# A change to a kernel

A Trainium2 kernel in raw Bass. Each change is traced through the code before it is run; then its result is given, and at the end why.

## The inputs

From the reference program:

~~~python
D_MODEL = 1024
BATCH = 1
SEQ = 1024
DEPTH = 1
DEC_BATCH = 8
DEC_SEQ = 4
PAST_LEN = 4096
PAGE_SIZE = 128
A_HEADS = 8
A_KDIM = 128
A_VDIM = D_MODEL // A_HEADS
A_KW = A_HEADS * A_KDIM
A_VW = A_HEADS * A_VDIM
A_CHUNK = 64
B_QHEADS = 16
B_KVHEADS = 2
B_HDIM = 64
B_GROUP = B_QHEADS // B_KVHEADS
B_QW = B_QHEADS * B_HDIM
B_KVW = B_KVHEADS * B_HDIM
WINDOW = 128
EPS = 1e-6
NEG = -1e30
SPLITS = (A_KW, A_KW, A_VW, A_VW, B_QW, B_KVW, B_KVW, B_QW, D_MODEL, D_MODEL)
IN_COLS = A_KW + A_KW + A_VW + A_VW + B_QW + B_KVW + B_KVW + B_QW + D_MODEL + D_MODEL
kernel_name = "hgrn2_swa_sink_gated_hybrid_step"
_drawn_inputs = setup_inputs
def setup_inputs(seed: int = 0) -> dict:
    key = jax.random.key(seed)
    ks = jax.random.split(key, 16)
    L = min(WINDOW, PAST_LEN)
    f32 = jnp.float32
    return {
        "x_prompt": jax.random.normal(ks[0], (BATCH, SEQ, D_MODEL), f32),
        "x_sample": jax.random.normal(ks[1], (DEC_BATCH, DEC_SEQ, D_MODEL), f32),
        "state_hgrn": 0.5 * jax.random.normal(ks[2], (DEPTH, DEC_BATCH, A_HEADS, A_KDIM, A_VDIM), f32),
        "cache_k": jax.random.normal(ks[3], (DEPTH, DEC_BATCH, L, B_KVHEADS, B_HDIM), f32),
        "cache_v": jax.random.normal(ks[4], (DEPTH, DEC_BATCH, L, B_KVHEADS, B_HDIM), f32),
        "norm_in": 1.0 + 0.02 * jax.random.normal(ks[5], (DEPTH, D_MODEL), f32),
        "w_in": jax.random.normal(ks[6], (DEPTH, D_MODEL, IN_COLS), f32) * D_MODEL ** -0.5,
        "lb_logits": 0.5 * jax.random.normal(ks[7], (DEPTH + 1, A_KW), f32),
        "a_gnorm": 1.0 + 0.02 * jax.random.normal(ks[8], (DEPTH, A_VDIM), f32),
        "b_sinks": 0.5 * jax.random.normal(ks[9], (DEPTH, B_QHEADS), f32),
        "w_pa": jax.random.normal(ks[10], (DEPTH, A_VW, D_MODEL), f32) * A_VW ** -0.5,
        "w_pb": jax.random.normal(ks[11], (DEPTH, B_QW, D_MODEL), f32) * B_QW ** -0.5,
        "w_out": jax.random.normal(ks[12], (DEPTH, D_MODEL, D_MODEL), f32) * D_MODEL ** -0.5,
        "norm_final": 1.0 + 0.02 * jax.random.normal(ks[13], (D_MODEL,), f32),
    }
def setup_inputs(seed=0):
    import zlib
    import numpy as np
    out = dict(_drawn_inputs(seed))
    spreads = {}
    factors = {'a_gnorm': 22.662, 'b_sinks': 200.0, 'norm_final': 20.54, 'w_pb': 4.859}
    for name, (base, spread) in spreads.items():
        noise = np.random.default_rng([zlib.crc32(name.encode()), seed]).standard_normal(out[name].shape)
        drawn = base * np.exp(spread * noise) if base else spread * noise
        out[name] = __import__('jax').numpy.asarray(drawn.astype(out[name].dtype))
    for name, factor in factors.items():
        out[name] = (out[name] * factor).astype(out[name].dtype)
    return out
~~~

## The kernel

This version passes the check below. Parts that the changes do not touch are left out, as marked.

~~~python
from contextlib import ExitStack
import concourse.bass as bass
from concourse import mybir
F32 = mybir.dt.float32
F32R = mybir.dt.float32r
I32 = mybir.dt.int32
ALU = mybir.AluOpType
ACT = mybir.ActivationFunctionType
P = 128
D = 1024
KT = D // P
SEQ = 1024
NB, DEC = 8, 4
NS = NB * DEC
T = SEQ + NS
NC = SEQ // P
SLOTS = 3
W = T // SLOTS
HEADS = 8
QH, HD = 16, 64
EPS = 1e-6
QU = 4
OFFSET = -1e33
CLAMP = 85.0
OFF = dict(q=0, f=1024, i=2048, z=3072, qb=4096, kb=5120, vb=5248, zb=5376, ga=6400, gb=7424)
class Steps:
    def __init__(self, order):
        self.base, self.names, self.now, total = {}, {}, {}, 0
        for phase, names, rounds, skip in order:
            assert len(set(names)) == len(names), phase
            self.base[phase], self.names[phase], self.now[phase] = total - skip, names, skip
            total += len(names) * rounds - skip
    def at(self, where, step):
        phase, i = where
        return i * len(self.names[phase]) + (self.base[phase] + self.names[phase].index(step) + 1)
    def tick(self, where, step):
        phase = where[0]
        want = self.names[phase][self.now[phase] % len(self.names[phase])]
        assert want == step, f"{phase}: {step} stands where {want} is due"
        self.now[phase] += 1
        return 1
class Blocks:
    def __init__(self, first, per, i):
        self.first, self.per, self.i = first, per, i
    def __call__(self, k):
        return (self.i * self.per + (self.first + k), (self.first + k) % 2,
                self.i * (self.per // 2) + (self.first + k) // 2)
def hybrid_step(nc, x_prompt, x_sample, state_hgrn, cache_k, cache_v, norm_in, w_in, lb_logits, a_gnorm,
                b_sinks, w_pa, w_pb, w_out, norm_final, c_ident, c_causal, c_causal_s, c_batch,
                c_dist, c_slopes, c_bias_s,
                y_prompt, y_sample, st_prompt, ck_prompt, cv_prompt, st_sample, ck_sample, cv_sample):
    per_tile = [f"{s}{t}" for t in range(NC + 1) for s in ("ss", "ln", "rstd", "hi_a", "hi_b")]
    next_head = lambda s: [s + "0", s + "1", s + "2"]
    turn_order = ["t0", "t1", "t2"] + [x for n in range(8) for x in ([f"o{n}"] + ([f"t{n + 3}"] if n < 5 else []))]
    tiles8 = lambda s: [f"{s}{n}" for n in range(8)]
    units = lambda s, k, n=QU: [f"{s}{u}" for u in range(n * k, n * (k + 1))]
    quarters = range(2 * NC // QU)
    exps = [x for k in quarters for x in [f"es0_{k}", f"es1_{k}"] + units("p", k)]
    softmax = (["b0", "b1", "sk", "qs"] + [x for k in quarters for x in units("t", k) + [f"nm0_{k}", f"nm1_{k}"]] + ["zs"]
               + [x for k in quarters for x in [f"dn{k}", f"rd{k}"] + units("n", k)])
    norms = ["rl0", "rl1", "rls", "rx"]
    exponentials = ["v0", "ebl", "ebs", "xkD", "v1", "x64", "x32", "v2", "xdq", "xdk", "xqI"]
    turned = ["vt0", "vt1", "vts"]
    act = Steps([
        ("pro", ["lb0", "lb1"] + per_tile + next_head("sf") + ["lnf"] + next_head("sigq") + next_head("sigz"), 1, 0),
        ("head", norms + exponentials + turned + next_head("sf")
         + ["lnf", "sigq0", "sq0", "sq1", "sqs", "sigq1", "sigq2"] + next_head("sigz"), HEADS - 1, len(norms)),
        ("last", norms + exponentials + turned + ["sq0", "sq1", "sqs", "fl0", "fl1", "fls", "fx"], 1, 0),
        ("split_a", tiles8("h"), 1, 0),
        ("pa", next_head("sg"), HEADS, 0),
        ("kv", next_head("k") + next_head("v") + ["vt0", "vts", "kt", "ks"] + next_head("q") + next_head("sigz"), 1, 0),
# ... lines 72 to 78 left out
    ])
    exponents = ["kf", "scan", "kDa", "kDs", "a64q", "a64k", "a32q", "a32k", "cs", "css", "xa", "xas", "xc"]
    products = ["kD", "m64q", "m64k", "m32q", "m32k", "dqm", "dkm", "qIm", "kt0", "kt1", "kts"]
    chain = [f"s{c}" for c in range(1, NC + 1)]
    dve = Steps([
        ("pro", ["par", "lbm", "lbd0", "lbd1", "lbs", "lbr", "lb", "oml", "noml", "ones"]
         + [f"{s}{t}" for t in range(NC + 1) for s in ("xn", "lo_a", "lo_b")] + ["att0", "atts0", "reset", "reset_p", "reset_s"] + exponents + next_head("q") + next_head("z"), 1, 0),
        ("head", ["ha"] + products + chain + ["att0", "att1", "atts"] + exponents + ["q0", "gate0", "gate1", "gates", "q1",
                  "so0", "so1", "q2", "z0", "z1", "z2"], HEADS - 1, 1),
        ("last", ["ha"] + products + chain + ["att0", "att1", "atts", "gate0", "gate1", "gates", "so0", "so1", "hal"], 1, 0),
        ("split_a", tiles8("l"), 1, 0),
        ("pa", next_head("m"), HEADS, 0),
        ("kv", ["sel0", "sel1", "vt1"] + next_head("z"), 1, 0),
# ... lines 92 to 119 left out
    with ctx:
        def sb(name, shape, dt=F32, where=ctx):
            return where.enter_context(nc.sbuf_tensor(name, shape, dt))
        def sem(name):
            return ctx.enter_context(nc.semaphore(name))
        pj = [ctx.enter_context(nc.psum_tensor(f"pj{g}", [P, 512], F32)) for g in range(SLOTS)]
        ps_a, ps_b, ps_c, ps_d, ps_e = [ctx.enter_context(nc.psum_tensor(f"ps_{n}", [P, 512], F32)) for n in "abcde"]
        xn_h = sb("xn_h", [P, KT, T], F32R)
        xn_l = sb("xn_l", [P, KT, T], F32R)
# ... lines 129 to 138 left out
        rstd = sb("rstd", [P, 2, NC + 1])
        eps = sb("eps", [P, 1])
# ... lines 141 to 151 left out
        area = ExitStack()
# ... lines 153 to 167 left out
        S = sb("S", [P, NC, P], where=area)
# ... lines 169 to 171 left out
        E = sb("E", [P, NC + NB], where=area)
        cs = sb("cs", [P, 32 + NB], where=area)
        reset = sb("reset", [P, T], mybir.dt.bfloat16, where=area)
# ... lines 175 to 178 left out
        area = ExitStack()
# ... lines 180 to 183 left out
        area = ExitStack()
# ... lines 185 to 190 left out
        PT = sb("PT", [P, 3, 4, P], where=swa)
        k_out = sb("k_out", [P, 2, P], where=swa)
        dist = sb("dist", [P, 2 * P], where=swa)
        bias = sb("bias", [P, 2, 2 * P], where=swa)
# ... lines 195 to 218 left out
        area = ExitStack()
        wo_h = [sb("wo_h0", [P, KT, 512], F32R, where=area)]
        wo_l = [sb("wo_l0", [P, KT, 512], F32R, where=area)]
        sb("wo_pad", [P, HEADS * T - 2 * KT * 512], where=area)
        wo_h += [sb("wo_h1", [P, KT, 512], F32R, where=area)]
        wo_l += [sb("wo_l1", [P, KT, 512], F32R, where=area)]
        area.close()
        area = ExitStack()
        x_t = [sb(f"x_t{n}", [P, D], where=area) for n in range(3)]
        x_sq = sb("x_sq", [P, D], where=area)
        x_n = [sb(f"x_n{n}", [P, D], where=area) for n in range(2)]
        g_row = sb("g_row", [P, D], where=area)
        rows = sb("rows", [32, P], where=area)
        area.close()
        act_done, dve_done, pe_done, pool_done = sem("act_done"), sem("dve_done"), sem("pe_done"), sem("pool_done")
        w_loaded = [sem("w_loaded0"), sem("w_loaded1")]
        w_hi_ready, w_lo_ready, slot_done = sem("w_hi_ready"), sem("w_lo_ready"), sem("slot_done")
        x_loaded = [sem(f"x_loaded{n}") for n in range(3)]
        consts_loaded, g_loaded, masks_loaded = sem("consts_loaded"), sem("g_loaded"), sem("masks_loaded")
        s0_loaded, s0_stored, sp_stored = sem("s0_loaded"), sem("s0_stored"), sem("sp_stored")
        slopes_loaded, caches_loaded, bias_s_loaded = sem("slopes_loaded"), sem("caches_loaded"), sem("bias_s_loaded")
        caches_stored, wo_loaded, wo_hi_ready, wo_lo_ready = sem("caches_stored"), sem("wo_loaded"), sem("wo_hi_ready"), sem("wo_lo_ready")
        g_fin_loaded = sem("g_fin_loaded")
        xo_loaded = [sem(f"xo_loaded{n}") for n in range(3)]
# ... lines 243 to 246 left out
        GA, KV, QZ, GB, PB, END = 32, 48, 50, 66, 74, 82
# ... lines 248 to 256 left out
        half = lambda g: slice(g * 512, (g + 1) * 512)
        by_head = lambda a, k: a.rearrange("p (k n h) -> p k h n", h=2, n=QU // 2)[:, k, :, :]
        now_of = lambda i: ("last", 0) if is_last(i) else ("head", i)
        prev_of = lambda i: ("pro", 0) if is_first(i) else ("head", i - 1)
        is_first = lambda i: isinstance(i, int) and i == 0
        is_last = lambda i: isinstance(i, int) and i == HEADS - 1
        head_blocks = lambda i: Blocks(3, 4, i)
        block = ctx.enter_context(nc.Block())
        @block.sync
        def _(sp):
            def load(B, src, col):
                n, p, _ = B
                if not (isinstance(n, int) and n < 2):
                    sp.wait_ge(w_lo_ready, n - 1)
                for r in range(2):
                    sp.dma_start(w_raw[p][:, 4 * r:4 * r + 4, :], src[:, 4 * r:4 * r + 4, bass.ds(col, P)]).then_inc(w_loaded[p], 16)
            sp.dma_start(ident[:], c_ident).then_inc(consts_loaded, 16)
            sp.dma_start(rows[0:16, :], lb_logits.rearrange("l (h p) -> (l h) p", p=P)).then_inc(consts_loaded, 16)
            sp.dma_start(rows[16:17, :], a_gnorm).then_inc(consts_loaded, 16)
            sp.dma_start(g_row[:], norm_in.to_broadcast([P, D])).then_inc(g_loaded, 16)
            for t in range(3):
                sp.dma_start(x_t[t][:], x_prompt[0, t * P:(t + 1) * P, :]).then_inc(x_loaded[t], 16)
            pro = Blocks(0, 1, 0)
            load(pro(0), w_in_v, OFF["f"])
            load(pro(1), w_in_v, OFF["q"])
            for t in range(3, NC + 1):
                sp.wait_ge(dve_done, dve.at(("pro", 0), f"xn{t - 3}"))
                if t < NC:
                    sp.dma_start(x_t[t % 3][:], x_prompt[0, t * P:(t + 1) * P, :]).then_inc(x_loaded[t % 3], 16)
                else:
                    sp.dma_start(x_t[t % 3][0:NS, :], x_sample.rearrange("b t d -> (b t) d")).then_inc(x_loaded[t % 3], 16)
            load(pro(2), w_in_v, OFF["z"])
            sp.wait_ge(pe_done, pe.at(("pro", 0), f"xb{NC}"))
            sp.dma_start(causal[:], c_causal).then_inc(masks_loaded, 16)
            sp.dma_start(causal_s[:], c_causal_s).then_inc(masks_loaded, 16)
            sp.dma_start(batch_m[:], c_batch).then_inc(masks_loaded, 16)
            def head(i):
                B = head_blocks(i)
# ... lines 295 to 316 left out
            with nc.sync.Fori(0, HEADS - 1) as j:
                B = Blocks(GA, 2, j)
# ... lines 319 to 328 left out
            def load_pair(B, off, m):
                n, p, _ = B
                sp.wait_ge(w_lo_ready, n - 1)
                for r in range(2):
                    sp.dma_start(w_raw[p][:, :, r * HD:(r + 1) * HD],
                                 w_in_v[:, :, bass.ds(m * HD + (off + r * QH // 2 * HD), HD)]).then_inc(w_loaded[p], 16)
# ... lines 335 to 348 left out
            with nc.sync.Fori(0, HEADS - 1) as m:
                B = Blocks(QZ, 2, m)
# ... lines 351 to 360 left out
            def load_pb(B, col):
                n, p, _ = B
                sp.wait_ge(w_lo_ready, n - 1)
                for r in range(2):
                    sp.dma_start(w_raw[p][r * HD:(r + 1) * HD, :, :], w_pb_v[r, :, :, bass.ds(col, P)]).then_inc(w_loaded[p], 16)
            with nc.sync.Fori(0, 3) as j:
                B = Blocks(GB, 2, j)
# ... lines 368 to 372 left out
            def load_wo(c):
                if isinstance(c, int) and c == 0:
                    sp.wait_ge(dve_done, dve.at(("swa_s", 0), "h"))
                else:
                    sp.wait_ge(wo_lo_ready, c)
                sp.dma_start(wo_raw[:], w_out_v[:, :, bass.ds(c * P, P)]).then_inc(wo_loaded, 16)
            load_wo(0)
            with nc.sync.Fori(0, 3) as j:
                B = Blocks(PB, 2, j)
                load_pb(B(2), j * (2 * P) + 2 * P)
                load_pb(B(3), j * (2 * P) + 3 * P)
                load_wo(j + 1)
            for c in range(4, 8):
                load_wo(c)
            sp.wait_ge(dve_done, dve.at(("split_m", 0), "l7"))
            sp.dma_start(g_fin[:], norm_final.rearrange("(o d) -> o d", o=1).to_broadcast([P, D])).then_inc(g_fin_loaded, 16)
            def token_rows(prompt, sample, t):
                return prompt[0, t * P:(t + 1) * P, :] if t < NC else sample.rearrange("b t d -> (b t) d")
            def load_x(t):
                r = P if t < NC else NS
                sp.dma_start(x_o[t % 3][0:r, :], token_rows(x_prompt, x_sample, t)).then_inc(xo_loaded[t % 3], 16)
            for t in range(3):
                load_x(t)
            for t in range(NC + 1):
                r = P if t < NC else NS
                sp.wait_ge(dve_done, dve.at(("out", 0), f"yn{t}"))
                sp.dma_start(token_rows(y_prompt, y_sample, t), y_o[t % 3][0:r, :]).then_inc(y_stored[t % 3], 16)
                if t + 3 < NC + 1:
                    load_x(t + 3)
# ... lines 402 to 407 left out
        def _(g):
            def split_lo(B):
                n, p, _ = B
                g.wait_ge(w_hi_ready, n + 1)
                g.tensor_tensor(w_l[p][:], w_raw[p][:], w_h[p][:].bitcast(F32), ALU.subtract).then_inc(w_lo_ready, 1)
            pro = Blocks(0, 1, 0)
            g.memset(eps[:], EPS).then_inc(pool_done, pool.tick(("pro", 0), "z"))
            for n in range(3):
                split_lo(pro(n))
# ... lines 417 to 437 left out
            with nc.gpsimd.Fori(0, HEADS) as j:
                B = Blocks(GA, 2, j)
# ... lines 440 to 445 left out
            with nc.gpsimd.Fori(0, HEADS - 1) as m:
                B = Blocks(QZ, 2, m)
                split_lo(B(4))
                split_lo(B(5))
            with nc.gpsimd.Fori(0, 4) as j:
                B = Blocks(GB, 2, j)
                split_lo(B(2))
                split_lo(B(3))
            def wo_split_lo(c, half_, at):
                g.wait_ge(wo_hi_ready, c + 1)
                g.tensor_tensor(wo_l[half_][:, :, at], wo_raw[:], wo_h[half_][:, :, at].bitcast(F32), ALU.subtract).then_inc(wo_lo_ready, 1)
            for j in range(4):
                if j < 3:
# ... lines 459 to 464 left out
        def _(a):
            pr = ("pro", 0)
            nc.scalar.preload_act_table_set("natural_log_exp_and_others")
            def split_hi(B):
                n, p, h = B
                a.wait_ge(w_loaded[p], h * 32 + 32)
                if not (isinstance(n, int) and n < 2):
                    a.wait_ge(slot_done, n * 3 - 3)
                a.activation(w_h[p][:], w_raw[p][:], ACT.Copy).then_inc(w_hi_ready, 1)
            a.wait_ge(dve_done, dve.at(pr, "lbd1"))
            a.activation(lbt[:, 0, :], lbt[:, 0, :], ACT.Exp).then_inc(act_done, act.tick(pr, "lb0"))
            a.activation(lbt[:, 1, :], lbt[:, 1, :], ACT.Exp).then_inc(act_done, act.tick(pr, "lb1"))
            a.wait_ge(pool_done, pool.at(pr, "z"))
            pro = Blocks(0, 1, 0)
            split_hi(pro(0))
            split_hi(pro(1))
            for t in range(NC + 1):
                r = P if t < NC else NS
                a.wait_ge(x_loaded[t % 3], 16 * (t // 3 + 1))
                if t:
                    a.wait_ge(act_done, act.at(pr, f"ss{t - 1}"))
                a.activation(x_sq[0:r], x_t[t % 3][0:r, :], ACT.Square, accum_out=rstd[0:r, 0, t:t + 1]).then_inc(act_done, act.tick(pr, f"ss{t}"))
                a.wait_ge(act_done, act.at(pr, f"ss{t}"))
                a.activation(rstd[0:r, 0, t:t + 1], rstd[0:r, 0, t:t + 1], ACT.Ln, scale=1.0 / D, bias=eps[0:r]).then_inc(act_done, act.tick(pr, f"ln{t}"))
                a.wait_ge(act_done, act.at(pr, f"ln{t}"))
                a.activation(rstd[0:r, 1, t:t + 1], rstd[0:r, 0, t:t + 1], ACT.Exp, scale=-0.5).then_inc(act_done, act.tick(pr, f"rstd{t}"))
                for n, (bank, s) in enumerate((((ps_a, ps_c)[t % 2], "a"), ((ps_b, ps_d)[t % 2], "b"))):
                    a.wait_ge(pe_done, pe.at(pr, f"x{s}{t}"))
                    a.activation(xn_h[:, 4 * n:4 * n + 4, t * P:t * P + r], bank[:].rearrange("p (k t) -> p k t", k=4)[:, :, 0:r],
                                 ACT.Copy).then_inc(act_done, act.tick(pr, f"hi_{s}{t}"))
            def sig(where, name, n_slot, g, out):
                a.wait_ge(slot_done, n_slot)
                a.activation(out[:, span(g)], pj[g][:, 0:W], ACT.Sigmoid).then_inc(act_done, act.tick(where, f"{name}{g}"))
            def log_f(where, i):
                nc.scalar.preload_act_table_set("natural_log_exp_and_others")
                a.wait_ge(act_done, act.at(where, "sf2"))
                a.activation(b[:], k[:], ACT.Ln, scale=oml[:, bass.ds(i, 1)], bias=lb[:, bass.ds(i, 1)]).then_inc(act_done, act.tick(where, "lnf"))
                nc.scalar.preload_act_table(ACT.Sigmoid)
            for n, (name, out) in enumerate((("sf", k), ("sigq", q), ("sigz", zs))):
# ... lines 504 to 509 left out
            def head(i):
# ... lines 511 to 513 left out
                if not is_first(i):
                    nc.scalar.preload_act_table_set("natural_log_exp_and_others")
                    a.wait_ge(pe_done, pe.at(prev, "mss"))
                    a.activation(rs[:, half(0)], ps_a[:], ACT.Ln, bias=eps[:]).then_inc(act_done, act.tick(now, "rl0"))
                    a.activation(rs[:, half(1)], ps_b[:], ACT.Ln, bias=eps[:]).then_inc(act_done, act.tick(now, "rl1"))
                    a.activation(rs[:, SEQ:T], ps_d[:, 64:64 + NS], ACT.Ln, bias=eps[:]).then_inc(act_done, act.tick(now, "rls"))
                    a.wait_ge(act_done, act.at(now, "rls"))
                    a.activation(rs[:], rs[:], ACT.Exp, scale=-0.5).then_inc(act_done, act.tick(now, "rx"))
                if is_first(i):
                    nc.scalar.preload_act_table_set("natural_log_exp_and_others")
                if not last:
                    split_hi(B(1))
                def v_copy(g):
                    a.wait_ge(slot_done, B(0)[0] * 3 + (g + 1))
                    a.activation(vT[:, span(g)], pj[g][:, 0:W], ACT.Copy).then_inc(act_done, act.tick(now, f"v{g}"))
                def exp(name, need, out, src, scale=1.0):
                    a.wait_ge(dve_done, dve.at(prev, need))
                    a.activation(out, src, ACT.Exp, scale=scale).then_inc(act_done, act.tick(now, name))
                v_copy(0)
                if not is_first(i):
# ... lines 534 to 545 left out
                for n, (bank, cols) in enumerate(((ps_a, slice(0, 4)), (ps_b, slice(4, 8)))):
                    a.wait_ge(pe_done, pe.at(now, f"vt{n}"))
                    a.activation(v_tok[:, cols, :], bank[:].rearrange("p (c v) -> p c v", c=4), ACT.Copy).then_inc(act_done, act.tick(now, f"vt{n}"))
                a.wait_ge(pe_done, pe.at(now, "vts"))
                a.activation(v_tok[0:NS, NC, :], ps_e[0:NS, 0:P], ACT.Copy).then_inc(act_done, act.tick(now, "vts"))
                def squares():
                    a.wait_ge(pe_done, pe.at(now, "o0"))
                    a.activation(vT[:, half(0)], ps_e[:], ACT.Square).then_inc(act_done, act.tick(now, "sq0"))
                    a.wait_ge(pe_done, pe.at(now, "o1"))
                    a.activation(vT[:, half(1)], ps_c[:], ACT.Square).then_inc(act_done, act.tick(now, "sq1"))
                    a.wait_ge(pe_done, pe.at(now, "os"))
                    a.activation(vT[:, SEQ:T], ps_d[:, 0:NS], ACT.Square).then_inc(act_done, act.tick(now, "sqs"))
# ... lines 558 to 584 left out
            def split_rows(phase, src, hi):
                for n in range(KT):
                    a.activation(hi[:, n, :], src[:, n, :], ACT.Copy).then_inc(act_done, act.tick((phase, 0), f"h{n}"))
# ... lines 588 to 592 left out
            with nc.scalar.Fori(0, HEADS) as j:
                B = Blocks(GA, 2, j)
# ... lines 595 to 599 left out
            def copy(where, name, n_slot, g, out, scale=1.0):
                a.wait_ge(slot_done, n_slot)
                a.activation(out[:, span(g)], pj[g][:, 0:W], ACT.Copy, scale=scale).then_inc(act_done, act.tick(where, f"{name}{g}"))
# ... lines 603 to 665 left out
            for u in range(4):
                a.activation(sc_s[:, u, :], sc_s[:, u, :], ACT.Exp, bias=stat_s[:, 1, u:u + 1], accum_out=stat_s[:, 3, u:u + 1]).then_inc(act_done, act.tick(here, f"p{u}"))
            a.wait_ge(pe_done, pe.at(here, "pt"))
            a.activation(PT_s.rearrange("p a q -> p (a q)"), ps_a[:], ACT.Copy).then_inc(act_done, act.tick(here, "pt"))
            nc.scalar.preload_act_table(ACT.Sigmoid)
            a.wait_ge(dve_done, dve.at(here, "h"))
            with nc.scalar.Fori(0, 4) as j:
                B = Blocks(GB, 2, j)
# ... lines 674 to 681 left out
            def wo_split_hi(c, half_, at):
                a.wait_ge(wo_loaded, 16 * (c + 1))
                a.activation(wo_h[half_][:, :, at], wo_raw[:], ACT.Copy).then_inc(wo_hi_ready, 1)
            a.wait_ge(dve_done, dve.at(("split_b", 0), "l7"))
            for j in range(4):
# ... lines 687 to 696 left out
            for t in range(NC + 1):
# ... lines 698 to 701 left out
                else:
                    a.wait_ge(dve_done, dve.at(("split_m", 0), "l7"))
                a.activation(y_sq[0:r], y_o[t % 3][0:r, :], ACT.Square, accum_out=rstd[0:r, 0, t:t + 1]).then_inc(act_done, act.tick(here, f"ss{t}"))
                a.wait_ge(act_done, act.at(here, f"ss{t}"))
                a.activation(rstd[0:r, 0, t:t + 1], rstd[0:r, 0, t:t + 1], ACT.Ln, scale=1.0 / D, bias=eps[0:r]).then_inc(act_done, act.tick(here, f"ln{t}"))
                a.wait_ge(act_done, act.at(here, f"ln{t}"))
                a.activation(rstd[0:r, 1, t:t + 1], rstd[0:r, 0, t:t + 1], ACT.Exp, scale=-0.5).then_inc(act_done, act.tick(here, f"rs{t}"))
        @block.tensor
        def _(t):
            pr = ("pro", 0)
            def slot(B, g, xh=xn_h, xl=xn_l):
                n, p, _ = B
                if g == 0:
                    t.wait_ge(w_hi_ready, n + 1)
                    t.wait_ge(w_lo_ready, n + 1)
                passes = ((w_h[p], xh), (w_h[p], xl), (w_l[p], xh))
                for kt in range(KT):
                    for m, (w, x) in enumerate(passes):
                        mm = nc.tensor.matmul(pj[g][:, 0:W], w[:, kt, :], x[:, kt, span(g)],
                                              start=(kt == 0 and m == 0), stop=(kt == KT - 1 and m == 2))
                mm.then_inc(slot_done, 1)
            t.wait_ge(consts_loaded, 48)
            nc.tensor.transpose(ps_e[:, 0:17], rows[0:17, :], ident[0:17, 0:17]).then_inc(pe_done, pe.tick(pr, "par"))
            for n in range(NC + 1):
                r = P if n < NC else NS
                t.wait_ge(dve_done, dve.at(pr, f"xn{n}"))
                for m, (bank, s) in enumerate((((ps_a, ps_c)[n % 2], "a"), ((ps_b, ps_d)[n % 2], "b"))):
                    if n >= 2:
                        t.wait_ge(act_done, act.at(pr, f"hi_{s}{n - 2}"))
                        t.wait_ge(dve_done, dve.at(pr, f"lo_{s}{n - 2}"))
                    for j in range(4):
                        kt = 4 * m + j
                        mm = nc.tensor.transpose(bank[:, j * P:j * P + r], x_n[n % 2][0:r, kt * P:(kt + 1) * P], ident[0:r, 0:r])
                    mm.then_inc(pe_done, pe.tick(pr, f"x{s}{n}"))
            t.wait_ge(act_done, act.at(pr, f"hi_b{NC}"))
            t.wait_ge(dve_done, dve.at(pr, f"lo_b{NC}"))
            pro = Blocks(0, 1, 0)
            for g in range(SLOTS):
                slot(pro(0), g)
            for g in range(SLOTS):
                t.wait_ge(act_done, act.at(pr, f"sf{g}"))
                slot(pro(1), g)
            for g in range(SLOTS):
                t.wait_ge(dve_done, dve.at(pr, f"q{g}"))
                slot(pro(2), g)
# ... lines 747 to 750 left out
                def turn(bank, at, src, cols, name):
                    for j, c in enumerate(cols):
                        r = P if c < NC else NS
                        mm = nc.tensor.transpose(bank[0:r, at + j * P:at + (j + 1) * P], src[:, c * P:c * P + r], ident[:, :])
                    mm.then_inc(pe_done, pe.tick(now, name))
# ... lines 756 to 762 left out
                def gate_slot(k_block, name, by, g):
                    if not last:
                        t.wait_ge(by[0], by[1].at(now, f"{name}{g}"))
                        slot(B(k_block), g)
# ... lines 767 to 830 left out
            with nc.tensor.Fori(0, HEADS) as j:
                B = Blocks(GA, 2, j)
# ... lines 833 to 893 left out
                def out(n):
                    bank, o = (ps_d, ps_e)[n // 4], (n % 4) * P
                    if n % 2:
                        t.wait_ge(dve_done, dve.at(now, f"pt{n}"))
                    else:
                        t.wait_ge(act_done, act.at(now, f"pt{n}"))
                    for h in range(2):
                        rows_h = slice(h * HD, (h + 1) * HD)
                        for w in range(1 if n == 0 else 0, 2):
                            mm = nc.tensor.matmul(bank[rows_h, o:o + P], v_tk[:, n - 1 + w, rows_h], PT[:, n % 3, 2 * h + w, :],
                                                  start=(w == 0 or n == 0), stop=(w == 1))
                    mm.then_inc(pe_done, pe.tick(now, f"o{n}"))
# ... lines 906 to 955 left out
            with nc.tensor.Fori(0, 4) as j:
                B = Blocks(GB, 2, j)
# ... lines 958 to 962 left out
            with nc.tensor.Fori(0, 4) as j:
                B = Blocks(PB, 2, j)
# ... lines 965 to 988 left out
        def _(v):
# ... lines 990 to 995 left out
            v.wait_ge(dve_done, dve.at(pr, "lbm"))
            tt(lbt[:, 0, :], par[:, 0:8], lbt[:, 2, :], ALU.subtract).then_inc(dve_done, dve.tick(pr, "lbd0"))
            tt(lbt[:, 1, :], par[:, 8:16], lbt[:, 2, :], ALU.subtract).then_inc(dve_done, dve.tick(pr, "lbd1"))
            v.wait_ge(act_done, act.at(pr, "lb1"))
            tt(lbt[:, 2, :], lbt[:, 0, :], lbt[:, 1, :], ALU.add).then_inc(dve_done, dve.tick(pr, "lbs"))
            v.wait_ge(dve_done, dve.at(pr, "lbs"))
            v.reciprocal(lbt[:, 2, :], lbt[:, 2, :]).then_inc(dve_done, dve.tick(pr, "lbr"))
            v.wait_ge(dve_done, dve.at(pr, "lbr"))
            tt(lb[:], lbt[:, 0, :], lbt[:, 2, :], ALU.mult).then_inc(dve_done, dve.tick(pr, "lb"))
            v.wait_ge(dve_done, dve.at(pr, "lb"))
            v.tensor_scalar(oml[:], lb[:], -1.0, 1.0, ALU.mult, ALU.add).then_inc(dve_done, dve.tick(pr, "oml"))
            v.tensor_scalar(noml[:], lb[:], 1.0, -1.0, ALU.mult, ALU.add).then_inc(dve_done, dve.tick(pr, "noml"))
            v.memset(mean_m[:], 1.0 / P).then_inc(dve_done, dve.tick(pr, "ones"))
            for t in range(NC + 1):
                r = P if t < NC else NS
                if t == 0:
                    v.wait_ge(g_loaded, 16)
                v.wait_ge(act_done, act.at(pr, f"rstd{t}"))
                if t >= 2:
                    v.wait_ge(pe_done, pe.at(pr, f"xb{t - 2}"))
                v.scalar_tensor_tensor(out=x_n[t % 2][0:r, :], in0=x_t[t % 3][0:r, :], scalar=rstd[0:r, 1, t:t + 1], in1=g_row[0:r, :],
                                       op0=ALU.mult, op1=ALU.mult).then_inc(dve_done, dve.tick(pr, f"xn{t}"))
                for n, (bank, s) in enumerate((((ps_a, ps_c)[t % 2], "a"), ((ps_b, ps_d)[t % 2], "b"))):
                    v.wait_ge(act_done, act.at(pr, f"hi_{s}{t}"))
                    tt(xn_l[:, 4 * n:4 * n + 4, t * P:t * P + r], bank[:].rearrange("p (k t) -> p k t", k=4)[:, :, 0:r],
                       xn_h[:, 4 * n:4 * n + 4, t * P:t * P + r].bitcast(F32), ALU.subtract).then_inc(dve_done, dve.tick(pr, f"lo_{s}{t}"))
            v.wait_ge(pe_done, pe.at(pr, f"xb{NC}"))
            v.memset(att[:], 0.0).then_inc(dve_done, dve.tick(pr, "att0"))
            v.memset(att_s[:], 0.0).then_inc(dve_done, dve.tick(pr, "atts0"))
            v.memset(reset[:], 1.0).then_inc(dve_done, dve.tick(pr, "reset"))
            v.wait_ge(dve_done, dve.at(pr, "reset"))
            v.memset(reset[:, 0:SEQ:P], 0.0).then_inc(dve_done, dve.tick(pr, "reset_p"))
            v.memset(reset[:, SEQ:T:DEC], 0.0).then_inc(dve_done, dve.tick(pr, "reset_s"))
            def gated(where, name, g, out):
                v.wait_ge(act_done, act.at(where, f"{'sigq' if name == 'q' else 'sigz'}{g}"))
                tt(out[:, span(g)], out[:, span(g)], pj[g][:, 0:W], ALU.mult).then_inc(dve_done, dve.tick(where, f"{name}{g}"))
            def exponents_of(now, i):
                def need(steps, sem_, name):
                    v.wait_ge(sem_, steps.at(now, name))
                def done(name):
                    return dve.tick(now, name)
                need(act, act_done, "lnf")
                v.tensor_scalar(k[:], k[:], noml[:, bass.ds(i, 1)], oml[:, bass.ds(i, 1)], ALU.mult, ALU.add).then_inc(dve_done, done("kf"))
                if now[0] == "pro":
                    v.wait_ge(dve_done, dve.at(pr, "reset_s"))
                v.tensor_tensor_scan(b[:], reset[:], b[:], 0.0, ALU.mult, ALU.add).then_inc(dve_done, done("scan"))
                need(dve, dve_done, "scan")
                bc = chunks(b[:, 0:SEQ])
                bs = b[:, SEQ:T].rearrange("p (b t) -> p b t", b=NB)
                tt(chunks(kD[:, 0:SEQ]), bc[:, :, P - 1:P].to_broadcast([P, NC, P]), bc, ALU.subtract).then_inc(dve_done, done("kDa"))
                tt(kD[:, SEQ:T].rearrange("p (b t) -> p b t", b=NB), bs[:, :, DEC - 1:DEC].to_broadcast([P, NB, DEC]), bs, ALU.subtract).then_inc(dve_done, done("kDs"))
                for h, d in ((64, d64), (32, d32)):
                    n = SEQ // (2 * h)
                    bh = b[:, 0:SEQ].rearrange("p (c s t) -> p c s t", s=2, t=h)
                    mid = bh[:, :, 0, h - 1:h].to_broadcast([P, n, h])
                    tt(d[:, :, 1, :], bh[:, :, 1, :], mid, ALU.subtract).then_inc(dve_done, done(f"a{h}q"))
                    tt(d[:, :, 0, :], mid, bh[:, :, 0, :], ALU.subtract).then_inc(dve_done, done(f"a{h}k"))
                bd = b[:, 0:SEQ].rearrange("p (c t) -> p c t", t=32)
                tt(cs[:, 0:32].rearrange("p (c o) -> p c o", o=1), bd[:, :, 0:1], bd[:, :, 31:32], ALU.add).then_inc(dve_done, done("cs"))
                tt(cs[:, 32:40].rearrange("p (c o) -> p c o", o=1), bs[:, :, 0:1], bs[:, :, DEC - 1:DEC], ALU.add).then_inc(dve_done, done("css"))
                need(dve, dve_done, "css")
                v.scalar_tensor_tensor(out=dk[:, 0:SEQ].rearrange("p (c t) -> p c t", t=32), in0=cs[:, 0:32].rearrange("p (c o) -> p c o", o=1).to_broadcast([P, 32, 32]),
                                       scalar=0.5, in1=bd, op0=ALU.mult, op1=ALU.subtract).then_inc(dve_done, done("xa"))
                v.scalar_tensor_tensor(out=dk[:, SEQ:T].rearrange("p (c t) -> p c t", t=DEC), in0=cs[:, 32:40].rearrange("p (c o) -> p c o", o=1).to_broadcast([P, NB, DEC]),
                                       scalar=0.5, in1=bs, op0=ALU.mult, op1=ALU.subtract).then_inc(dve_done, done("xas"))
                need(dve, dve_done, "xas")
                v.tensor_scalar(dk[:], dk[:], CLAMP, -CLAMP, ALU.min, ALU.max).then_inc(dve_done, done("xc"))
            exponents_of(pr, 0)
            for g in range(SLOTS):
# ... lines 1065 to 1067 left out
            def head(i):
# ... lines 1069 to 1071 left out
                def need(steps, sem_, name):
                    v.wait_ge(sem_, steps.at(now, name))
                def done(name):
                    return dve.tick(now, name)
                if not is_first(i):
                    need(act, act_done, "rx")
                    tt(ha[:, bass.ds(i - 1, 1), :], ha[:, bass.ds(i - 1, 1), :], rs[:].rearrange("p (o t) -> p o t", o=1), ALU.mult).then_inc(dve_done, done("ha"))
                v.wait_ge(dve_done, dve.at(prev, "q2"))
                need(act, act_done, "xkD")
# ... lines 1081 to 1115 left out
                def gate(name, squared, bank, cols, src):
                    need(act, act_done, squared)
                    v.scalar_tensor_tensor(out=ha[:, bass.ds(i, 1), cols], in0=bank[:, src].rearrange("p (o t) -> p o t", o=1), scalar=par[:, 16:17],
                                           in1=zs[:, cols].rearrange("p (o t) -> p o t", o=1), op0=ALU.mult, op1=ALU.mult).then_inc(dve_done, done(name))
# ... lines 1120 to 1142 left out
            def split_rows(phase, src, hi, lo):
                for n in range(KT):
                    v.wait_ge(act_done, act.at((phase, 0), f"h{n}"))
                    tt(lo[:, n, :], src[:, n, :], hi[:, n, :].bitcast(F32), ALU.subtract).then_inc(dve_done, dve.tick((phase, 0), f"l{n}"))
            split_rows("split_a", ha, hl_h, hl_l)
            one = lambda a: a.rearrange("p (o t) -> p o t", o=1)
            with nc.vector.Fori(0, HEADS) as j:
                B = Blocks(GA, 2, j)
# ... lines 1151 to 1163 left out
            def negate(now, k, new, old, sink, scores_next=len(quarters)):
                v.tensor_scalar(new(0), old(0), sink(0), -1.0, ALU.max, ALU.mult).then_inc(dve_done, dve.tick(now, f"nm0_{k}"))
                if scores_next < len(quarters):
                    v.wait_ge(pe_done, pe.at(now, f"s{2 * scores_next + 1}"))
                v.tensor_scalar(new(1), old(1), sink(1), -1.0, ALU.max, ALU.mult).then_inc(dve_done, dve.tick(now, f"nm1_{k}"))
            def normalise(now, k, st, first, last, target, keys):
                v.wait_ge(act_done, act.at(now, f"p{last - 1}"))
                tt(st[:, 3, first:last], st[:, 3, first:last], st[:, 2, first:last], ALU.add).then_inc(dve_done, dve.tick(now, f"dn{k}"))
                v.wait_ge(dve_done, dve.at(now, f"dn{k}"))
                v.reciprocal(st[:, 4, first:last], st[:, 3, first:last]).then_inc(dve_done, dve.tick(now, f"rd{k}"))
                v.wait_ge(dve_done, dve.at(now, f"rd{k}"))
                for u in range(first, last):
                    v.tensor_scalar(target[:, u, keys(u)], target[:, u, keys(u)], st[:, 4, u:u + 1], None, ALU.mult).then_inc(dve_done, dve.tick(now, f"n{u}"))
# ... lines 1177 to 1183 left out
                def biased(u):
                    n, h = u // 2, u % 2
                    (bank, o), lo = score_bank(n, h), P if n == 0 else 0
                    v.tensor_tensor_reduce(out=scores[:, u, lo:2 * P], in0=bank[:, o + lo:o + 2 * P], in1=bias[:, h, lo:2 * P],
                                           scale=1.0, scalar=-3e38, op0=ALU.add, op1=ALU.max,
                                           accum_out=stat[:, 0, u:u + 1]).then_inc(dve_done, dve.tick(now, f"t{u}"))
# ... lines 1190 to 1258 left out
_INS = ["x_prompt", "x_sample", "state_hgrn", "cache_k", "cache_v", "norm_in", "w_in", "lb_logits", "a_gnorm",
        "b_sinks", "w_pa", "w_pb", "w_out", "norm_final"]
_CONSTS = ["c_ident", "c_causal", "c_causal_s", "c_batch", "c_dist", "c_slopes", "c_bias_s"]
_OUTS = [(1, 1024, 1024), (8, 4, 1024), (1, 1, 8, 128, 128), (1, 1, 128, 2, 64), (1, 1, 128, 2, 64),
# ... lines 1263 to 1266 left out
    ss, st = np.arange(NS)[:, None], np.arange(NS)[None, :]
# ... lines 1268 to 1286 left out
def kernel(**inputs):
# ... lines 1288 to 1294 left out
    for name, a in [(n, inputs[n]) for n in _INS] + [(n, constants[n]) for n in _CONSTS]:
        a = _np.ascontiguousarray(a)
        arrays[f"in_{name}_dram"] = a
        args.append(nc.dram_tensor(f"in_{name}_dram", a.shape, _mybir.dt.from_np(a.dtype), kind="ExternalInput").ap())
    for i, shape in enumerate(_OUTS):
        args.append(nc.dram_tensor(f"out_{i}_dram", shape, _mybir.dt.float32, kind="ExternalOutput").ap())
# ... lines 1301 to 1304 left out
~~~

## The check

Each version is built for the chip and then run in the instruction-level simulator with its race detector on. The run must end, and the outputs must be finite and agree with the reference within bounds. A version can fail by a data race, a semaphore race, a deadlock, NaN or inf, wrong values, a read of memory that it has not written, or a refusal by the build. The simulator fills memory that was never written with NaN and refuses most reads of bytes that still belong to an earlier tile.

## Change 1, to the kernel above

~~~diff
--- before.py
+++ after.py
@@ -49,7 +49,8 @@
                 b_sinks, w_pa, w_pb, w_out, norm_final, c_ident, c_causal, c_causal_s, c_batch,
                 c_dist, c_slopes, c_bias_s,
                 y_prompt, y_sample, st_prompt, ck_prompt, cv_prompt, st_sample, ck_sample, cv_sample):
-    per_tile = [f"{s}{t}" for t in range(NC + 1) for s in ("ss", "ln", "rstd", "hi_a", "hi_b")]
+    per_tile = lambda first, second: [f"{s}{t - d}" for t in range(NC + 2) for d, names in ((0, first), (1, second))
+                                      for s in names if 0 <= t - d <= NC]
     next_head = lambda s: [s + "0", s + "1", s + "2"]
     turn_order = ["t0", "t1", "t2"] + [x for n in range(8) for x in ([f"o{n}"] + ([f"t{n + 3}"] if n < 5 else []))]
     tiles8 = lambda s: [f"{s}{n}" for n in range(8)]
@@ -62,7 +63,7 @@
     exponentials = ["v0", "ebl", "ebs", "xkD", "v1", "x64", "x32", "v2", "xdq", "xdk", "xqI"]
     turned = ["vt0", "vt1", "vts"]
     act = Steps([
-        ("pro", ["lb0", "lb1"] + per_tile + next_head("sf") + ["lnf"] + next_head("sigq") + next_head("sigz"), 1, 0),
+        ("pro", ["lb0", "lb1"] + per_tile(["ss", "ln", "rstd"], ["hi_a", "hi_b"]) + next_head("sf") + ["lnf"] + next_head("sigq") + next_head("sigz"), 1, 0),
         ("head", norms + exponentials + turned + next_head("sf")
          + ["lnf", "sigq0", "sq0", "sq1", "sqs", "sigq1", "sigq2"] + next_head("sigz"), HEADS - 1, len(norms)),
         ("last", norms + exponentials + turned + ["sq0", "sq1", "sqs", "fl0", "fl1", "fls", "fx"], 1, 0),
@@ -82,7 +83,7 @@
     chain = [f"s{c}" for c in range(1, NC + 1)]
     dve = Steps([
         ("pro", ["par", "lbm", "lbd0", "lbd1", "lbs", "lbr", "lb", "oml", "noml", "ones"]
-         + [f"{s}{t}" for t in range(NC + 1) for s in ("xn", "lo_a", "lo_b")] + ["att0", "atts0", "reset", "reset_p", "reset_s"] + exponents + next_head("q") + next_head("z"), 1, 0),
+         + per_tile(["xn"], ["lo_a", "lo_b"]) + ["att0", "atts0", "reset", "reset_p", "reset_s"] + exponents + next_head("q") + next_head("z"), 1, 0),
         ("head", ["ha"] + products + chain + ["att0", "att1", "atts"] + exponents + ["q0", "gate0", "gate1", "gates", "q1",
                   "so0", "so1", "q2", "z0", "z1", "z2"], HEADS - 1, 1),
         ("last", ["ha"] + products + chain + ["att0", "att1", "atts", "gate0", "gate1", "gates", "so0", "so1", "hal"], 1, 0),
@@ -224,7 +225,7 @@
         wo_l += [sb("wo_l1", [P, KT, 512], F32R, where=area)]
         area.close()
         area = ExitStack()
-        x_t = [sb(f"x_t{n}", [P, D], where=area) for n in range(3)]
+        x_t = [sb(f"x_t{n}", [P, D], where=area) for n in range(NC + 1)]
         x_sq = sb("x_sq", [P, D], where=area)
         x_n = [sb(f"x_n{n}", [P, D], where=area) for n in range(2)]
         g_row = sb("g_row", [P, D], where=area)
@@ -233,7 +234,7 @@
         act_done, dve_done, pe_done, pool_done = sem("act_done"), sem("dve_done"), sem("pe_done"), sem("pool_done")
         w_loaded = [sem("w_loaded0"), sem("w_loaded1")]
         w_hi_ready, w_lo_ready, slot_done = sem("w_hi_ready"), sem("w_lo_ready"), sem("slot_done")
-        x_loaded = [sem(f"x_loaded{n}") for n in range(3)]
+        x_loaded = sem("x_loaded")
         consts_loaded, g_loaded, masks_loaded = sem("consts_loaded"), sem("g_loaded"), sem("masks_loaded")
         s0_loaded, s0_stored, sp_stored = sem("s0_loaded"), sem("s0_stored"), sem("sp_stored")
         slopes_loaded, caches_loaded, bias_s_loaded = sem("slopes_loaded"), sem("caches_loaded"), sem("bias_s_loaded")
@@ -260,6 +261,8 @@
         prev_of = lambda i: ("pro", 0) if is_first(i) else ("head", i - 1)
         is_first = lambda i: isinstance(i, int) and i == 0
         is_last = lambda i: isinstance(i, int) and i == HEADS - 1
+        turn_banks = lambda t: (((ps_a, ps_c)[t % 2], "a"), ((ps_b, ps_d)[t % 2], "b"))
+        tile_rows = lambda t: P if t < NC else NS
         head_blocks = lambda i: Blocks(3, 4, i)
         block = ctx.enter_context(nc.Block())
         @block.sync
@@ -270,21 +273,21 @@
                     sp.wait_ge(w_lo_ready, n - 1)
                 for r in range(2):
                     sp.dma_start(w_raw[p][:, 4 * r:4 * r + 4, :], src[:, 4 * r:4 * r + 4, bass.ds(col, P)]).then_inc(w_loaded[p], 16)
+            def token_rows(prompt, sample, t):
+                return prompt[0, t * P:(t + 1) * P, :] if t < NC else sample.rearrange("b t d -> (b t) d")
+            def load_tokens(t):
+                sp.dma_start(x_t[t][0:tile_rows(t), :], token_rows(x_prompt, x_sample, t)).then_inc(x_loaded, 16)
+            pro = Blocks(0, 1, 0)
+            load_tokens(0)
             sp.dma_start(ident[:], c_ident).then_inc(consts_loaded, 16)
             sp.dma_start(rows[0:16, :], lb_logits.rearrange("l (h p) -> (l h) p", p=P)).then_inc(consts_loaded, 16)
             sp.dma_start(rows[16:17, :], a_gnorm).then_inc(consts_loaded, 16)
             sp.dma_start(g_row[:], norm_in.to_broadcast([P, D])).then_inc(g_loaded, 16)
-            for t in range(3):
-                sp.dma_start(x_t[t][:], x_prompt[0, t * P:(t + 1) * P, :]).then_inc(x_loaded[t], 16)
-            pro = Blocks(0, 1, 0)
+            load_tokens(1)
             load(pro(0), w_in_v, OFF["f"])
+            for t in range(2, NC + 1):
+                load_tokens(t)
             load(pro(1), w_in_v, OFF["q"])
-            for t in range(3, NC + 1):
-                sp.wait_ge(dve_done, dve.at(("pro", 0), f"xn{t - 3}"))
-                if t < NC:
-                    sp.dma_start(x_t[t % 3][:], x_prompt[0, t * P:(t + 1) * P, :]).then_inc(x_loaded[t % 3], 16)
-                else:
-                    sp.dma_start(x_t[t % 3][0:NS, :], x_sample.rearrange("b t d -> (b t) d")).then_inc(x_loaded[t % 3], 16)
             load(pro(2), w_in_v, OFF["z"])
             sp.wait_ge(pe_done, pe.at(("pro", 0), f"xb{NC}"))
             sp.dma_start(causal[:], c_causal).then_inc(masks_loaded, 16)
@@ -386,8 +389,6 @@
                 load_wo(c)
             sp.wait_ge(dve_done, dve.at(("split_m", 0), "l7"))
             sp.dma_start(g_fin[:], norm_final.rearrange("(o d) -> o d", o=1).to_broadcast([P, D])).then_inc(g_fin_loaded, 16)
-            def token_rows(prompt, sample, t):
-                return prompt[0, t * P:(t + 1) * P, :] if t < NC else sample.rearrange("b t d -> (b t) d")
             def load_x(t):
                 r = P if t < NC else NS
                 sp.dma_start(x_o[t % 3][0:r, :], token_rows(x_prompt, x_sample, t)).then_inc(xo_loaded[t % 3], 16)
@@ -476,22 +477,25 @@
             a.activation(lbt[:, 1, :], lbt[:, 1, :], ACT.Exp).then_inc(act_done, act.tick(pr, "lb1"))
             a.wait_ge(pool_done, pool.at(pr, "z"))
             pro = Blocks(0, 1, 0)
-            split_hi(pro(0))
-            split_hi(pro(1))
-            for t in range(NC + 1):
-                r = P if t < NC else NS
-                a.wait_ge(x_loaded[t % 3], 16 * (t // 3 + 1))
-                if t:
-                    a.wait_ge(act_done, act.at(pr, f"ss{t - 1}"))
-                a.activation(x_sq[0:r], x_t[t % 3][0:r, :], ACT.Square, accum_out=rstd[0:r, 0, t:t + 1]).then_inc(act_done, act.tick(pr, f"ss{t}"))
-                a.wait_ge(act_done, act.at(pr, f"ss{t}"))
-                a.activation(rstd[0:r, 0, t:t + 1], rstd[0:r, 0, t:t + 1], ACT.Ln, scale=1.0 / D, bias=eps[0:r]).then_inc(act_done, act.tick(pr, f"ln{t}"))
-                a.wait_ge(act_done, act.at(pr, f"ln{t}"))
-                a.activation(rstd[0:r, 1, t:t + 1], rstd[0:r, 0, t:t + 1], ACT.Exp, scale=-0.5).then_inc(act_done, act.tick(pr, f"rstd{t}"))
-                for n, (bank, s) in enumerate((((ps_a, ps_c)[t % 2], "a"), ((ps_b, ps_d)[t % 2], "b"))):
-                    a.wait_ge(pe_done, pe.at(pr, f"x{s}{t}"))
-                    a.activation(xn_h[:, 4 * n:4 * n + 4, t * P:t * P + r], bank[:].rearrange("p (k t) -> p k t", k=4)[:, :, 0:r],
-                                 ACT.Copy).then_inc(act_done, act.tick(pr, f"hi_{s}{t}"))
+            for t in range(NC + 2):
+                if t <= NC:
+                    r = tile_rows(t)
+                    a.wait_ge(x_loaded, 16 * (t + 1))
+                    if t:
+                        a.wait_ge(act_done, act.at(pr, f"ss{t - 1}"))
+                    a.activation(x_sq[0:r], x_t[t][0:r, :], ACT.Square, accum_out=rstd[0:r, 0, t:t + 1]).then_inc(act_done, act.tick(pr, f"ss{t}"))
+                    a.wait_ge(act_done, act.at(pr, f"ss{t}"))
+                    a.activation(rstd[0:r, 0, t:t + 1], rstd[0:r, 0, t:t + 1], ACT.Ln, scale=1.0 / D, bias=eps[0:r]).then_inc(act_done, act.tick(pr, f"ln{t}"))
+                    a.wait_ge(act_done, act.at(pr, f"ln{t}"))
+                    a.activation(rstd[0:r, 1, t:t + 1], rstd[0:r, 0, t:t + 1], ACT.Exp, scale=-0.5).then_inc(act_done, act.tick(pr, f"rstd{t}"))
+                if t >= 1:
+                    u = t - 1
+                    for n, (bank, s) in enumerate(turn_banks(u)):
+                        a.wait_ge(pe_done, pe.at(pr, f"x{s}{u}"))
+                        a.activation(xn_h[:, 4 * n:4 * n + 4, u * P:u * P + tile_rows(u)], bank[:].rearrange("p (k t) -> p k t", k=4)[:, :, 0:tile_rows(u)],
+                                     ACT.Copy).then_inc(act_done, act.tick(pr, f"hi_{s}{u}"))
+                if t in (1, NC):
+                    split_hi(pro(t // NC))
             def sig(where, name, n_slot, g, out):
                 a.wait_ge(slot_done, n_slot)
                 a.activation(out[:, span(g)], pj[g][:, 0:W], ACT.Sigmoid).then_inc(act_done, act.tick(where, f"{name}{g}"))
@@ -722,10 +726,11 @@
                 mm.then_inc(slot_done, 1)
             t.wait_ge(consts_loaded, 48)
             nc.tensor.transpose(ps_e[:, 0:17], rows[0:17, :], ident[0:17, 0:17]).then_inc(pe_done, pe.tick(pr, "par"))
+            pro = Blocks(0, 1, 0)
             for n in range(NC + 1):
-                r = P if n < NC else NS
+                r = tile_rows(n)
                 t.wait_ge(dve_done, dve.at(pr, f"xn{n}"))
-                for m, (bank, s) in enumerate((((ps_a, ps_c)[n % 2], "a"), ((ps_b, ps_d)[n % 2], "b"))):
+                for m, (bank, s) in enumerate(turn_banks(n)):
                     if n >= 2:
                         t.wait_ge(act_done, act.at(pr, f"hi_{s}{n - 2}"))
                         t.wait_ge(dve_done, dve.at(pr, f"lo_{s}{n - 2}"))
@@ -733,11 +738,12 @@
                         kt = 4 * m + j
                         mm = nc.tensor.transpose(bank[:, j * P:j * P + r], x_n[n % 2][0:r, kt * P:(kt + 1) * P], ident[0:r, 0:r])
                     mm.then_inc(pe_done, pe.tick(pr, f"x{s}{n}"))
-            t.wait_ge(act_done, act.at(pr, f"hi_b{NC}"))
-            t.wait_ge(dve_done, dve.at(pr, f"lo_b{NC}"))
-            pro = Blocks(0, 1, 0)
-            for g in range(SLOTS):
-                slot(pro(0), g)
+                for g in range(SLOTS):
+                    done = -(-(g + 1) * W // P) - 1
+                    if n == min(done + 1, NC):
+                        t.wait_ge(act_done, act.at(pr, f"hi_b{done}"))
+                        t.wait_ge(dve_done, dve.at(pr, f"lo_b{done}"))
+                        slot(pro(0), g)
             for g in range(SLOTS):
                 t.wait_ge(act_done, act.at(pr, f"sf{g}"))
                 slot(pro(1), g)
@@ -1006,19 +1012,22 @@
             v.tensor_scalar(oml[:], lb[:], -1.0, 1.0, ALU.mult, ALU.add).then_inc(dve_done, dve.tick(pr, "oml"))
             v.tensor_scalar(noml[:], lb[:], 1.0, -1.0, ALU.mult, ALU.add).then_inc(dve_done, dve.tick(pr, "noml"))
             v.memset(mean_m[:], 1.0 / P).then_inc(dve_done, dve.tick(pr, "ones"))
-            for t in range(NC + 1):
-                r = P if t < NC else NS
-                if t == 0:
-                    v.wait_ge(g_loaded, 16)
-                v.wait_ge(act_done, act.at(pr, f"rstd{t}"))
-                if t >= 2:
-                    v.wait_ge(pe_done, pe.at(pr, f"xb{t - 2}"))
-                v.scalar_tensor_tensor(out=x_n[t % 2][0:r, :], in0=x_t[t % 3][0:r, :], scalar=rstd[0:r, 1, t:t + 1], in1=g_row[0:r, :],
-                                       op0=ALU.mult, op1=ALU.mult).then_inc(dve_done, dve.tick(pr, f"xn{t}"))
-                for n, (bank, s) in enumerate((((ps_a, ps_c)[t % 2], "a"), ((ps_b, ps_d)[t % 2], "b"))):
-                    v.wait_ge(act_done, act.at(pr, f"hi_{s}{t}"))
-                    tt(xn_l[:, 4 * n:4 * n + 4, t * P:t * P + r], bank[:].rearrange("p (k t) -> p k t", k=4)[:, :, 0:r],
-                       xn_h[:, 4 * n:4 * n + 4, t * P:t * P + r].bitcast(F32), ALU.subtract).then_inc(dve_done, dve.tick(pr, f"lo_{s}{t}"))
+            v.wait_ge(g_loaded, 16)
+            for t in range(NC + 2):
+                if t <= NC:
+                    r = tile_rows(t)
+                    v.wait_ge(act_done, act.at(pr, f"rstd{t}"))
+                    if t >= 2:
+                        v.wait_ge(pe_done, pe.at(pr, f"xb{t - 2}"))
+                    v.scalar_tensor_tensor(out=x_n[t % 2][0:r, :], in0=x_t[t][0:r, :], scalar=rstd[0:r, 1, t:t + 1], in1=g_row[0:r, :],
+                                           op0=ALU.mult, op1=ALU.mult).then_inc(dve_done, dve.tick(pr, f"xn{t}"))
+                if t >= 1:
+                    u = t - 1
+                    for n, (bank, s) in enumerate(turn_banks(u)):
+                        v.wait_ge(act_done, act.at(pr, f"hi_{s}{u}"))
+                        at = (slice(None), slice(4 * n, 4 * n + 4), slice(u * P, u * P + tile_rows(u)))
+                        tt(xn_l[at], bank[:].rearrange("p (k t) -> p k t", k=4)[:, :, 0:tile_rows(u)], xn_h[at].bitcast(F32),
+                           ALU.subtract).then_inc(dve_done, dve.tick(pr, f"lo_{s}{u}"))
             v.wait_ge(pe_done, pe.at(pr, f"xb{NC}"))
             v.memset(att[:], 0.0).then_inc(dve_done, dve.tick(pr, "att0"))
             v.memset(att_s[:], 0.0).then_inc(dve_done, dve.tick(pr, "atts0"))
~~~

### Trace

1. The diff, hunk by hunk.
- `per_tile` becomes a function of two name lists, the second delayed by one tile. It feeds the "pro" phase of `act` and `dve`.
- `x_t` goes from 3 buffers to 9. `x_sq`, `x_n`, `g_row` and `rows` shift behind them in the same area.
- `x_loaded` goes from three semaphores to one.
- `turn_banks` and `tile_rows` are new helpers.
- Sync queue: all nine token loads go out with no wait, mixed with constants and the weight loads of `pro(0)` and `pro(1)`. `token_rows` moves up.
- ScalarE: `hi` runs one tile late, and the `split_hi` calls move to t=1 and t=8.
- TensorE: the slots of `pro(0)` are issued inside the transpose loop.
- VectorE: `lo` runs one tile late.

2. Do the step lists match the tick calls? For `act`, t=0 gives ss0, ln0, rstd0. Then t=1 gives ss1, ln1, rstd1, hi_a0, hi_b0. A middle trip, t=5, gives ss5, ln5, rstd5, hi_a4, hi_b4, and t=9 gives hi_a8, hi_b8. The code ticks in that order, because `if t <= NC` precedes `if t >= 1`. For `dve`, the order is xn0, then xn1, lo_a0, lo_b0, ending with lo_a8, lo_b8, again as coded. The `tick` assertion holds on the printed lines. The TensorE transposes keep their xa, xb order and the slots tick no `pe` step.

3. Space. Nine tiles of 4096 bytes are 36864 bytes. `x_sq` 4096, `x_n` 8192, `g_row` 4096 and `rows` 512 bring the area to 53760 bytes. The preceding `wo` area has four tensors of 8\*512\*4 = 16384 bytes, plus a pad of (8\*1056 - 8192)\*4 = 1024, which makes 66560 bytes. If both areas start at the same base, as the close-and-reopen pattern suggests, the peak is not raised. The lines that set the base are partly left out.

4. Does the larger area now overlie something written earlier in the prologue? The visible candidates `att`, `att_s` and `reset` are set after `v.wait_ge(pe_done, pe.at(pr, f"xb{NC}"))`. The mask loads also wait for xb8. The first sigmoid into `k` follows hi_b8 in ScalarE's queue, and hi_b8 waits for xb8, which waits for xn8, the last read of `x_t` and `g_row`. `rows` is read once, by the "par" transpose, which is earlier on TensorE. No overlap hazard shows in the printed lines.

5. Could the early slots hang? `done = -(-(g+1)*W // P) - 1` with W=352 gives: g=0, ceil(352/128)-1 = 2, at n=3. For g=1, ceil(704/128)-1 = 5, at n=6. For g=2, ceil(1056/128)-1 = 8, at n=min(9,8)=8. At n=3 TensorE has already issued xa3 and xb3, then waits for hi_b2 and lo_b2. ScalarE at t=3 runs rstd3 and then hi_2, which needs xa2 and xb2, both issued. VectorE at t=3 runs xn3, needing xb1, and then lo_2. The slot also needs `w_hi_ready` 1 and `w_lo_ready` 1. `split_hi(pro(0))` runs at t=1 once `w_loaded[0]` is 32, and the Pool split follows it. No cycle.

6. At n=8, xa8 waits for hi_a6 (ScalarE t=7) and lo_a6 (VectorE t=7). After that, slot 2 waits for hi_b8 and lo_b8 at t=9. ScalarE's t=8 trip holds `split_hi(pro(1))`, which waits only for `w_loaded[1]` at 32, because n=1 skips the slot wait. The load of `pro(1)` is issued without waits. `load(pro(2))` waits for `w_lo_ready` 1, which is reached through t=1. This closes too: `t in (1, NC)` with `t // NC` selects blocks 0 and 1 in order.

7. Banks and reused tiles. Tile u uses ps_a/ps_b when even and ps_c/ps_d when odd. A transpose of tile n waits for `hi_{s}{n - 2}` and `lo_{s}{n - 2}`, so writer and readers of a bank stay apart. VectorE's lo read waits for the hi read of the same bank. `x_n[t % 2]` is rewritten only after xb{t-2}. The slots write `pj[g]`, separate banks, and read `xn_h` columns 0 to 351, covered by tiles 0 to 2. For g=1, columns up to 703 end inside tile 5. Operand shapes for tile 8 stay at 32 rows and 32 columns. Nothing here.

8. The token loads. Sync issues `load_tokens(0)`, the constants, `load_tokens(1)`, the weight load, then `load_tokens(2)` through 8, each `.then_inc(x_loaded, 16)`. None waits for another or for a consumer. All nine can therefore be in flight on one semaphore, whose total is 144.
ScalarE waits `a.wait_ge(x_loaded, 16 * (t + 1))`: 16 at t=0, 80 at t=4, 144 at t=8. Can the 32 be met by increments other than those of loads 0 and 1?

9. By the Trainium skill's DMA page, each participating engine posts +1 when its own share lands, completion is not FIFO per issuing engine, and two in-flight DMAs sharing a semaphore let a wait for 16\*(k+1) pass before DMA k has landed. With a 128-row tile, k is 16. For t=1, load 0's sixteen, fifteen increments from load 1 and one from load 2 on a faster engine already make 32. The Square then reads `x_t[1]` while one engine's partitions are still missing. The same holds for 48 and so on up to 128. Of the waits from t=1 on, only 144, the full total, is unambiguous.
From t=1 on the same-queue order does not close it, since issue order is not completion order across the 16 engines. Neither does a later wait: xn1 trusts rstd1, which trusts this wait.

10. Is an equivalent pattern present elsewhere? Before the change, `x_loaded[t % 3]` had one load in flight, because each reissue waited for xn{t-3}, which follows the consumer's wait. `w_loaded[p]` counts 32 for two transfers and the next pair waits for `w_lo_ready`. `consts_loaded` is awaited at its total, 48. `wo_loaded` is gated by `wo_lo_ready`. The partial-count wait over ungated loads is new with this change.

11. Ranking. Deadlock, tick order, banks, tile reuse and space close on the printed lines. What remains is the `x_loaded` wait at 16\*(t+1) for t=1 to 7, which increments of different loads can meet; it stands from the second tile on, on any schedule. The underlying unordered read of `x_t[1]` is its consequence, so a detector should name the semaphore first. The forecast is a semaphore race. The doubt left is whether the simulator treats loads on one queue as completing in order.

Verdict before the run: it fails with a semaphore race (chance of passing: 9 in 100).

### Result

The version failed with a semaphore race.

~~~text
SemaphoreRace: Activation (I-626) waits for semaphore $109 x_loaded >= 32, which can be met by SP (I-57) (incremented it to 32) and also by SP (I-66) (incremented it to 144): on hardware the wait may pass after either.
~~~

## Trying a fix

Steps 8 and 9 found this fault. Activation (I-626) is the wait of trip t=1, 16 * (1 + 1) = 32 on $109 x_loaded; SP (I-57) brings the count to 32 and SP (I-66) to 144, the total of nine ungated loads. A repair has to give each load its own semaphore.

~~~diff
--- before.py
+++ after.py
@@ -235,5 +235,5 @@
         w_loaded = [sem("w_loaded0"), sem("w_loaded1")]
         w_hi_ready, w_lo_ready, slot_done = sem("w_hi_ready"), sem("w_lo_ready"), sem("slot_done")
-        x_loaded = sem("x_loaded")
+        x_loaded = [sem(f"x_loaded{n}") for n in range(NC + 1)]
         consts_loaded, g_loaded, masks_loaded = sem("consts_loaded"), sem("g_loaded"), sem("masks_loaded")
         s0_loaded, s0_stored, sp_stored = sem("s0_loaded"), sem("s0_stored"), sem("sp_stored")
@@ -277,5 +277,5 @@
                 return prompt[0, t * P:(t + 1) * P, :] if t < NC else sample.rearrange("b t d -> (b t) d")
             def load_tokens(t):
-                sp.dma_start(x_t[t][0:tile_rows(t), :], token_rows(x_prompt, x_sample, t)).then_inc(x_loaded, 16)
+                sp.dma_start(x_t[t][0:tile_rows(t), :], token_rows(x_prompt, x_sample, t)).then_inc(x_loaded[t], 16)
             pro = Blocks(0, 1, 0)
             load_tokens(0)
@@ -481,5 +481,5 @@
                 if t <= NC:
                     r = tile_rows(t)
-                    a.wait_ge(x_loaded, 16 * (t + 1))
+                    a.wait_ge(x_loaded[t], 16)
                     if t:
                         a.wait_ge(act_done, act.at(pr, f"ss{t - 1}"))
~~~

Each of the nine semaphores receives one increment of 16, and ScalarE waits for that full count before it reads `x_t[t]`. VectorE's read follows through `rstd{t}`. The nine loads stay ungated and the early slots stay. The cost is eight more semaphores. The remaining risk is a second fault that the first one hid, such as the larger token area meeting a tile of a left-out line. It weighs little. Chance of passing: 90 in 100.

The patched version passed the check.

The run confirms that nine semaphores, each awaited at 16, pass the check; the patched version was not run on a chip. The patch cures the fault and gives up no overlap: the loads stay ungated, and the nine buffers and early slots stay. The cause's "has to give each load its own semaphore" is too strong, since waiting for the full 144 before the first Square would also be sound, at the price of that overlap.

## Why change 1 failed

The rule is in the Trainium skill's DMA page: a DMA's engines finish independently, so with several DMAs in flight on one semaphore a wait for part of their total can pass before the load it stands for has landed. Before the change, the wait on `xn{t - 3}` held back each reload, so each of the three semaphores had one load in flight. On a chip the Square could read partitions of `x_t` not yet loaded, so harm is real; not run there.

The trace in hindsight. The forecast before the change was right, and steps 8 and 9 decided it. Step 11 placed the fault at the waits of t=1 to 7; the message names the one of t=1. The doubt whether the simulator orders loads of one queue is settled for these two loads: its race detector does not take the increments of SP (I-57) and SP (I-66) as ordered. Steps 3 and 4 rested partly on left-out lines about area bases. The patched version keeps the nine buffers and passes, so those doubts close for the simulator.

To carry over. When prefetch depth grows and DMA loads lose the wait that separated them, check that each load in flight has its own semaphore, or that every increment which a wait on a shared one does not count is ordered after that wait or after the increments that it counts. A wait for the full total leaves no increment uncounted.
